# A change to a kernel

A Trainium2 kernel in Tile for eight cores. Each change is traced through the code before it is run; then its result is given, and at the end why.

## The inputs

From the reference program:

~~~python
D_MODEL = 1024
BATCH = 1
SEQ = 256
DEPTH = 2
CHUNK = 64
HEAD_DIM = 64
BLOCK_Q = 128
EPS = 1e-6
A_HEADS = 8
A_KV_HEADS = 2
WINDOW = 128
WINDOW_CHUNKS = WINDOW // CHUNK
B_HEADS = 8
C_HEADS = 8
N_BRANCHES = 3
A_Q = A_HEADS * HEAD_DIM
A_KV = A_KV_HEADS * HEAD_DIM
B_W = B_HEADS * HEAD_DIM
C_W = C_HEADS * HEAD_DIM
IN_SIZES = (A_Q, A_KV, A_KV, B_W, B_W, B_W, B_HEADS, C_W, C_W, C_W, N_BRANCHES * D_MODEL)
IN_COLS = sum(IN_SIZES)
FORGET_OFF = A_Q + 2 * A_KV + 3 * B_W
PEER_HEADS = 8
PEER_NKEYS = 128
PEER_EXPERTS = PEER_NKEYS * PEER_NKEYS
PEER_DKEY = 128
PEER_TOPK = 16
PEER_BLOCK = 128
ADA_PARTS = 6
kernel_name = "chunk_causal_hybrid_gated_mixers_peer"
_drawn_inputs = setup_float32
def setup_float32(seed: int = 0) -> dict:
    key = jax.random.key(0)
    ks = jax.random.split(key, 24)
    f32 = jnp.float32
    D, L = D_MODEL, DEPTH
    def nrm(k, shape, scale):
        return jax.random.normal(k, shape, f32) * scale
    col_scale = jnp.ones((IN_COLS,), f32).at[FORGET_OFF:FORGET_OFF + B_HEADS].set(0.1)
    return {
        'x': nrm(ks[0], (BATCH, SEQ, D), 1.0),
        'c': nrm(ks[1], (BATCH, D), 1.0),
        'w_ada': nrm(ks[2], (L, D, ADA_PARTS * D), 0.5 * D ** -0.5),
        'b_ada': nrm(ks[3], (L, ADA_PARTS * D), 0.02),
        'norm1_g': 1.0 + nrm(ks[4], (L, D), 0.02),
        'w_in': nrm(ks[5], (L, D, IN_COLS), D ** -0.5) * col_scale,
        'b_gate': nrm(ks[6], (L, N_BRANCHES, D), 0.02),
        'q_norm_a': 1.0 + nrm(ks[7], (L, HEAD_DIM), 0.02),
        'k_norm_a': 1.0 + nrm(ks[8], (L, HEAD_DIM), 0.02),
        'sinks': nrm(ks[9], (L, A_HEADS), 0.5),
        'q_norm_b': 1.0 + nrm(ks[10], (L, HEAD_DIM), 0.02),
        'k_norm_b': 1.0 + nrm(ks[11], (L, HEAD_DIM), 0.02),
        'b_forget': 2.0 + 4.0 * jax.random.uniform(ks[12], (L, B_HEADS), f32),
        'w_out_a': nrm(ks[13], (L, A_Q, D), A_Q ** -0.5),
        'w_out_b': nrm(ks[14], (L, B_W, D), B_W ** -0.5),
        'w_out_c': nrm(ks[15], (L, C_W, D), C_W ** -0.5),
        'w_out': nrm(ks[16], (L, D, D), D ** -0.5),
        'norm2_g': 1.0 + nrm(ks[17], (L, D), 0.02),
        'w_query': nrm(ks[18], (L, D, PEER_HEADS * PEER_DKEY), D ** -0.5),
        'q_norm_peer': 1.0 + nrm(ks[19], (L, PEER_DKEY), 0.02),
        'sub_keys_1': nrm(ks[20], (L, PEER_HEADS, PEER_NKEYS, PEER_DKEY // 2), (PEER_DKEY // 2) ** -0.5),
        'sub_keys_2': nrm(ks[21], (L, PEER_HEADS, PEER_NKEYS, PEER_DKEY // 2), (PEER_DKEY // 2) ** -0.5),
        'expert_u': nrm(ks[22], (L, PEER_EXPERTS, D), D ** -0.5),
        'expert_v': nrm(ks[23], (L, PEER_EXPERTS, D), 0.5),
    }
def setup_float32(seed=0):
    import zlib
    import numpy as np
    out = dict(_drawn_inputs(seed))
    spreads = {}
    factors = {'norm1_g': 5.408,
     'b_gate': 8.0,
     'q_norm_a': 8.0,
     'k_norm_a': 8.0,
     'sinks': 7.264,
     'q_norm_b': 8.0,
     'k_norm_b': 8.0,
     'norm2_g': 3.197,
     'q_norm_peer': 3.22}
    for name, (base, spread) in spreads.items():
        noise = np.random.default_rng([zlib.crc32(name.encode()), seed]).standard_normal(out[name].shape)
        drawn = base * np.exp(spread * noise) if base else spread * noise
        out[name] = jnp.asarray(drawn.astype(out[name].dtype))
    for name, factor in factors.items():
        out[name] = (out[name] * factor).astype(out[name].dtype)
    return out
def setup_inputs():
    return {k: jnp.asarray(v).astype(jnp.bfloat16) for k, v in setup_float32(0).items()}
~~~

## The kernel

This version passes the check below. Parts that the changes do not touch are left out, as marked.

~~~python
import numpy as np
import ml_dtypes
from concourse import mybir
import concourse.bass as bass
F32 = mybir.dt.float32
BF = mybir.dt.bfloat16
F16 = mybir.dt.float16
U32 = mybir.dt.uint32
AF = mybir.ActivationFunctionType
OP = mybir.AluOpType
AX = mybir.AxisListType
GROUPS = [list(range(8))]
EPS = 1e-6
D = 1024
OFF_QA, OFF_KA, OFF_VA = 0, 512, 640
OFF_QB, OFF_KB, OFF_VB, OFF_FB = 768, 1280, 1792, 2304
OFF_QC, OFF_KC, OFF_VC, OFF_GL = 2312, 2824, 3336, 3848
NEG = -1e30
def input_shard_spec():
    m8 = ("core_a", "core_b", "hbm")
    return {
        "expert_u": (None, m8, None),
        "expert_v": (None, m8, None),
        "sub_keys_1": (None, m8, None, None),
        "sub_keys_2": (None, m8, None, None),
    }
def _constants():
    bf = ml_dtypes.bfloat16
    q = np.arange(128)
    ab = np.full((8, 128, 384), NEG, np.float32)
    bm = np.full((128, 384), NEG, np.float32)
    for h in range(8):
        slope = 2.0 ** -(h + 1)
        for tb, c0, nk in ((0, 0, 128), (1, 128, 256)):
# ... lines 35 to 37 left out
            ok = (cd >= 0) & (cd < 2)
            ab[h, :, c0:c0 + nk] = np.where(ok, -slope * np.abs(qp - kp), NEG)
            bm[:, c0:c0 + nk] = np.where(kp <= qp, 0.0, NEG)
    k = np.arange(128)
# ... lines 42 to 47 left out
    triT = -(k[:, None] >= k[None, :]).astype(np.float32)
    ident = np.eye(128, dtype=np.float32)
    iota8 = np.repeat(np.arange(128, dtype=np.float32), 8)[None, :].repeat(128, 0)
    i16 = np.tile(np.arange(16, dtype=np.float32), (128, 1))
    pack = np.concatenate([ident, tri3, triT, cm, bm, i16, -np.ones((128, 128), np.float32)], 1).astype(bf)
    idx7 = np.tile(np.arange(128, dtype=np.uint32), (128, 4))
    pos = np.concatenate([
        (np.arange(4)[:, None] * 16 + np.arange(16)[None, :]).reshape(-1),
        (np.arange(4, 16)[:, None] * 16 + np.arange(3)[None, :]).reshape(-1)])
    pos = np.tile(pos.astype(np.uint32), (128, 2))
    c32 = np.concatenate([ident, triT, -np.ones((128, 128), np.float32)], 1)
    return pack, ab.astype(bf), c32, ident.astype(np.float16), iota8.astype(np.float16), np.concatenate([idx7, pos], 1).astype(np.uint32)
def kernel(tc, ins, outs):
    nc = tc.nc
    out = outs[0]
    V, S, P = nc.vector, nc.scalar, nc.tensor
    pack_np, ab_np, c32_np, id16_np, iota8_np, ints_np = _constants()
    d_pack = nc.inline_tensor(pack_np, name="cpack")
    d_ab = nc.inline_tensor(ab_np, name="cab")
    d_iota8 = nc.inline_tensor(iota8_np, name="ciota")
    d_c32 = nc.inline_tensor(c32_np, name="cc32")
    d_id16 = nc.inline_tensor(id16_np, name="cid16")
    d_ints = nc.inline_tensor(ints_np, name="cints")
    pid = nc.sync.partition_id()
    def ds(a, n):
        return bass.ds(a, n)
    import contextlib
    es = contextlib.ExitStack()
    with es:
        cst = es.enter_context(tc.sbuf_pool(name="cst", bufs=1))
        wts = es.enter_context(tc.sbuf_pool(name="wts", bufs=1))
        sb = es.enter_context(tc.sbuf_pool(name="sb", bufs=1))
        ps = es.enter_context(tc.psum_pool(name="ps", bufs=1))
        shared = {"yd0": "ya", "yd1": "yb", "yd2": "yc", "act0": "ya", "act1": "yb", "xnat": "yb",
                  "Gs0": "yc", "Gs1": "ha", "hTm": "ha", "hTlo": "gb", "ah0": "yc", "ah1": "ha", "hr0": "yc", "hr1": "hT", "Gd0": "ga", "Gd1": "gb", "wos": "gb", "wod": "yc",
                  "pos0": "oh1", "pos1": "oh1", "pod0": "sqn", "ibx": "sqn", "eq": "oh2", "wrm": "mgacc", "pod1": "qkc", "qkT": "hT", "junk": "sc", "dg0": "qT", "dg1": "sqq", "xo0": "sc", "xo1": "qkn"}
        nbuf = {"oh1": 2, "oh2": 2}
        def tl(shape, dt, tag, pool=None, bufs=None):
            t = shared.get(tag, tag)
            bufs = nbuf.get(t, bufs)
            kw = {} if bufs is None else {"bufs": bufs}
            return (pool or sb).tile(list(shape), dt, name=tag, tag=t, **kw)
        def pg(shape, dt=F32):
            return ps.tile(list(shape), dt, name="pg", tag="pg", bufs=4)
        def pu(shape, dt=F32):
            return ps.tile(list(shape), dt, name="pu", tag="pu", bufs=2)
        def pv(shape, dt=F32):
            return ps.tile(list(shape), dt, name="pv", tag="pv", bufs=2)
        def mm(o, l, r, start, stop, skip=False):
            return P.matmul(o, lhsT=l, rhs=r, start=start, stop=stop, skip_group_check=skip).ins
        ET = mybir.EngineType
        es.enter_context(tc.manual_schedule(engines={ET.PE, ET.Activation, ET.DVE, ET.SP}))
        def xchs(*parts):
            with tc.collective(replica_groups=GROUPS, shared_outs=[d for d, _, _ in parts], sems=len(parts)) as cc:
                incs = [cc.remote_dma_broadcast_einops(d, s_, remote_sem=m, **kw) for m, (d, s_, kw) in zip(cc.sems, parts)]
                for m, inc, (d, _, _) in zip(cc.sems, incs, parts):
                    cc.wait_inc(m, inc, acquire=[d])
        def xch(dst, src, **kw):
            xchs((dst, src, kw))
        bulk = []
        gate = []
        def after(i, dep):
            tc.add_manual_dep(i, dep.name, mybir.DependencyInfo(mybir.DependencyClass.Sync, mybir.DependencyReason.DATA),
                              reason="keep the rings free for the exchanges")
        def bulk_dma(lag=2, /, **kw):
            i = nc.sync.dma_start(**kw).ins
            if len(bulk) >= lag:
                after(i, bulk[-lag])
            if gate:
                after(i, gate.pop())
            bulk.append(i)
        W = [dict(), dict()]
        def load_c(l):
            w = wts.tile([128, 8, 128], BF, name="w_c", tag="w_c")
            src = ins["w_in"][l].rearrange("(k p) c -> p k c", p=128)
            bulk_dma(9 if l == 0 else 3, out=w[:, :, 0:64], in_=src[:, :, ds(pid * 64 + OFF_QC, 64)])
            bulk_dma(9 if l == 0 else 3, out=w[:, :, 64:128], in_=src[:, :, ds(pid * 64 + OFF_KC, 64)])
            return w
        def load_nat(l):
            w = wts.tile([128, 8, 449], BF, name="w_nat", tag="w_nat")
            src = ins["w_in"][l].rearrange("(k p) c -> p k c", p=128)
            kvh = nc.sync.snap(pid // 4)
            def part(lst):
                for c0, off in lst:
                    bulk_dma(9 if l == 0 else 3, out=w[:, :, c0:c0 + 64], in_=src[:, :, ds(off, 64)])
            def fb():
                nc.sync.dma_start(out=w[:, :, 256:257], in_=src[:, :, ds(pid + OFF_FB, 1)], allow_slow_non_contiguous=True)
            part(((0, pid * 64 + OFF_QA), (64, kvh * 64 + OFF_KA)))
            if l == 1:
                part(((128, pid * 64 + OFF_QB), (192, pid * 64 + OFF_KB)))
            def vals():
                fb()
                if l == 0:
                    part(((128, pid * 64 + OFF_QB), (192, pid * 64 + OFF_KB)))
                part(((257, kvh * 64 + OFF_VA), (321, pid * 64 + OFF_VB), (385, pid * 64 + OFF_VC)))
            return w, vals
        def load_gate(l):
            w = wts.tile([128, 8, 384], BF, name="w_gate", tag="w_gate")
            src = ins["w_in"][l].rearrange("(k p) c -> p k c", p=128)
            for b in (2, 1, 0):
                bulk_dma(3, out=w[:, :, b * 128:(b + 1) * 128], in_=src[:, :, ds(pid * 128 + OFF_GL + b * 1024, 128)])
            return w
        def load_abc(l):
            w = wts.tile([64, 3, 8, 128], BF, name="w_abc", tag="w_abc")
            for b, n in enumerate(("w_out_a", "w_out_b", "w_out_c")):
                bulk_dma(4, out=w[:, b], in_=ins[n][l].rearrange("(h p) c -> p h c", p=64)[:, :, ds(pid * 128, 128)])
            return w
        def load_wo(l):
            w = wts.tile([128, 1024], BF, name="w_o", tag="w_o")
            bulk_dma(3, out=w[:], in_=ins["w_out"][l][ds(pid * 128, 128), :])
            return w
        def load_wq(l):
            w = wts.tile([128, 8, 128], BF, name="w_q", tag="w_q")
            bulk_dma(3, out=w[:], in_=ins["w_query"][l].rearrange("(k p) c -> p k c", p=128)[:, :, ds(pid * 128, 128)])
            kk = wts.tile([128, 2, 64], BF, name="kk", tag="kk")
            nc.sync.dma_start(out=kk[:, 0], in_=ins["sub_keys_1"][l, 0])
            nc.sync.dma_start(out=kk[:, 1], in_=ins["sub_keys_2"][l, 0])
            return w, kk
        def load_u(l, i):
            u = wts.tile([128, 4, 1024], BF, name="u_st", tag="u_st", bufs=2)
            for q in range(2):
                e0 = 512 * i + 256 * q
                bulk_dma(out=u[:, 2 * q:2 * q + 2], in_=ins["expert_u"][l, e0:e0 + 256, :].rearrange("(a p) d -> p a d", p=128))
            W[l].setdefault("u", []).append(u)
        def load_v(l, i, qs=(0, 1)):
            if "v" not in W[l]:
                W[l]["v"] = wts.tile([128, 16, 1024], BF, name="v_w", tag="v_w")
            for q in qs:
                j = 4 * i + 2 * q
                bulk_dma(out=W[l]["v"][:, j:j + 2], in_=ins["expert_v"][l, 128 * j:128 * j + 256, :].rearrange("(a p) d -> p a d", p=128))
# ... lines 178 to 180 left out
        def load_ada(i):
            l, base, per, off = ada_spec[i]
            t = wts.tile([128, 8, 256], BF, name="ada", tag="ada", bufs=2)
            bulk_dma(3, out=t[:], in_=wada[l].rearrange("(k p) c -> p k c", p=128)[:, :, ds(pid * per + base + off, 256)])
            adas.append(t)
        S.preload_act_table_set("natural_log_exp_and_others")
        cp = tl([128, pack_np.shape[1]], BF, "cp", cst)
        c32 = tl([128, 384], F32, "c32", cst)
        vr = tl([64, 128], BF, "vr", cst)
# ... lines 190 to 193 left out
        ident = cp[:, 0:128]
# ... lines 195 to 197 left out
        bmask = cp[:, 1024:1408]
        i16 = cp[:, 1408:1424]
        nones = cp[:, 1424:1552]
        id32, tri32, no32 = c32[:, 0:128], c32[:, 128:256], c32[:, 256:384]
# ... lines 202 to 215 left out
        for i, n in enumerate(("q_norm_a", "k_norm_a", "q_norm_b", "k_norm_b")):
            nc.gpsimd.dma_start(out=vr[42 + 2 * i:44 + 2 * i, 0:64], in_=ins[n][:, :])
        def warm(n, pool=None, first=False):
            wp = (pool or pv)([128, 512])
            for _ in range(n):
                mm(wp[:], wrm[:, 0:128] if first else ident, wrm[:] if first else cp[:, 128:640], True, True)
# ... lines 222 to 236 left out
        def flush(eng=None):
            while pend:
                pend.pop(0)(eng)
        def fillp(n, pool=pu):
            for _ in range(n):
                if not fillers or fillers[0][1] >= len(W[fillers[0][0]].get("u", ())):
                    return
                assert len(pend) < 2
                fillers.pop(0)[2](pool)
        def fill(n=1):
            for _ in range(n):
                flush()
                fillp(1)
        def add_u_fillers(l, uT, idx):
            for i in idx:
                for a in range(4):
                    def f(pool, i=i, a=a):
                        u = W[l]["u"][i]
                        pt = pool([128, 8, 128], BF)
                        for k in range(8):
                            P.transpose(pt[:, k], u[:, a, k * 128:(k + 1) * 128], ident)
                        e0 = (4 * i + a) * 128
                        def ev(eng):
                            nev[0] += 1
                            (eng or (V.tensor_copy if nev[0] % 2 else S.copy))(uT[:, :, e0:e0 + 128], pt[:])
                        pend.append(ev)
                    fillers.append((l, i, f))
        sil = tl([128, 8, 2], F16, "sil", cst)
        e_c = tl([128, 8], F32, "e_c")
        S.activation(e_c[:], c_sb[:], AF.Exp, scale=-1.0)
        V.tensor_scalar(e_c[:], e_c[:], 1.0, None, OP.add)
        V.reciprocal(e_c[:], e_c[:])
        V.tensor_tensor(e_c[:], e_c[:], c_sb[:], OP.mult)
        V.tensor_copy(sil[:, :, 0], e_c[:])
        V.tensor_tensor(sil[:, :, 1], e_c[:], sil[:, :, 0], OP.subtract)
        junk = tl([128, 1024], BF, "junk")
        ss0 = tl([128, 2], F32, "ss0")
        r0 = tl([128, 2], F32, "r0")
        for b in range(2):
            S.activation(junk[:], xnat[:, b], AF.Square, accum_out=ss0[:, b:b + 1])
            S.activation(r0[:, b:b + 1], ss0[:, b:b + 1], AF.Ln, scale=1.0 / D, bias=eps_t[:])
            S.activation(r0[:, b:b + 1], r0[:, b:b + 1], AF.Exp, scale=-0.5)
        def diag(b):
            V.tensor_scalar(dg[b][:, 0], ident, r0[:, b:b + 1], None, OP.mult)
            V.scalar_tensor_tensor(dg[b][:, 1], ident, r0[:, b:b + 1], dg[b][:, 0], OP.mult, OP.subtract)
        diag(0)
        vt_p = pv([128, 64], BF)
        P.transpose(vt_p[:, 0:18], vr[0:18, :], cp[0:18, 0:18])
        vt0 = tl([128, 18], F32, "vt0", cst)
        V.tensor_copy(vt0[:], vt_p[:, 0:18])
        def matvec(i, bias, dst, pool=None):
            w = adas[i]
            p = (pool or (pu if i else pv))([128, 2, 2])
            for j in range(2):
                for k in range(8):
                    mm(p[:, j], w[:, k, j * 128:(j + 1) * 128], sil[:, k], k == 0, k == 7)
            V.tensor_tensor(dst, p[:, :, 0], bias, OP.add)
            return V.tensor_tensor(dst, p[:, :, 1], dst, OP.add)
        modA_s = tl([128, 2], F32, "modA_s", cst)
        mod_ready = matvec(0, vt0[:, 0:2], modA_s[:]).ins
        diag(1)
        pts = [(pg if kq < 2 else pu)([128, 2, 256]) for kq in range(4)]
        for b in range(2):
            for k in range(8):
                for i in range(2):
                    mm(pts[k // 2][:, k % 2, b * 128:(b + 1) * 128], xnat[:, b, k * 128:(k + 1) * 128], dg[b][:, i], k % 2 + b + i == 0, b == 1 and i == 1, True)
        warm(4, None, True)
        gate.append(mod_ready)
        nat_vals()
        nc.sync.dma_start(out=cp[:, 128:], in_=d_pack[:, 128:])
        nc.sync.dma_start(out=c32[:], in_=d_c32[:, :])
        ab = tl([128, 384], BF, "ab", cst)
        nc.sync.dma_start(out=ab[:], in_=d_ab[ds(pid, 1), :, :].rearrange("o p k -> p (o k)"))
        load_u(0, 0)
        xown = tl([32, 1024], BF, "xown", cst)
        nc.sync.dma_start(out=id16[:], in_=d_id16[:, :])
        W[0]["gate"] = load_gate(0)
        W[0]["abc"] = load_abc(0)
        W[0]["wo"] = load_wo(0)
        load_ada(1)
        W[0]["wq"], W[0]["kk"] = load_wq(0)
        modA = tl([128, 8, 2], F32, "modA", cst)
        xch(modA[:], modA_s[:], repeat="R p f -> S p R f")
        pidg = nc.gpsimd.partition_id()
        snk = tl([128, 2, 2], BF, "snk", cst)
        for l in range(2):
            nc.gpsimd.dma_start(out=snk[:, l, 0:1], in_=ins["sinks"][l:l + 1, ds(pidg, 1)].partition_broadcast(128))
            nc.gpsimd.dma_start(out=snk[:, l, 1:2], in_=ins["b_forget"][l:l + 1, ds(pidg, 1)].partition_broadcast(128))
        mA = modA[:].rearrange("p r j -> p (r j)")
        n1g = vt0[:, 2:18].rearrange("p (l k) -> p l k", l=2)
        mods = [dict(), dict()]
        a1 = tl([128, 8], F32, "a1_0", cst)
        V.scalar_tensor_tensor(a1[:], mA[:, 8:16], 1.0, n1g[:, 0], OP.add, OP.mult)
        mods[0]["a1"], mods[0]["sh1"] = a1[:], mA[:, 0:8]
        hT0 = tl([128, 8, 256], F16, "hTm")
        hT0lo = tl([128, 8, 256], F16, "hTlo")
        for kt in range(8):
            h32 = tl([128, 256], F32, "h32", bufs=4)
            hi0 = S.activation(h32[:], pts[kt // 2][:, kt % 2, :], AF.Identity, scale=mods[0]["a1"][:, kt:kt + 1], bias=mods[0]["sh1"][:, kt:kt + 1]).ins
            V.tensor_copy(hT0[:, kt, :], h32[:])
            (nc.gpsimd if kt in (2, 5) else V).tensor_tensor(hT0lo[:, kt, :], h32[:], hT0[:, kt, :], OP.subtract)
        late_in = [(xown[16 * h:16 * h + 16, :], ins["x"][0][ds(pidg * 16 + 128 * h, 16), :]) for h in range(2)]
        late_in += [(vr[34 + 3 * l:37 + 3 * l, :], ins["b_gate"][l][:, ds(pidg * 128, 128)]) for l in range(2)]
        late_in += [(vr[r:r + n, :], ins["b_ada"][l][ds(pidg * n * 128 + o, n * 128)].rearrange("(a b) -> a b", b=128))
                        for r, l, n, o in ((50, 0, 4, 2048), (54, 1, 2, 0), (56, 1, 4, 2048))]
        for o_, i_ in late_in:
            after(nc.gpsimd.dma_start(out=o_, in_=i_).ins, hi0)
        vt = tl([128, 60], F32, "vt", cst)
        n2g = vt[:, 18:34].rearrange("p (l k) -> p l k", l=2)
        nbg = tl([128, 6], F32, "nbg", cst)
        qnp = vt[:, 40:42]
        gqk = tl([64, 2, 4], F32, "gqk", cst)
        snf = tl([128, 2, 2], F32, "snf", cst)
        nsn = tl([128, 2, 2], F32, "nsn", cst)
        xT = tl([128, 8, 32], F32, "xT", cst)
        def small_vectors():
            vt_px = pu([128, 320], BF)
            vt_p2 = vt_px[:, 0:64]
            px = vt_px[:, 64:320].rearrange("p (k t) -> p k t", k=8)
            P.transpose(vt_p2[:, 0:60], vr[0:60, :], cp[0:60, 0:60])
            for k in range(8):
                P.transpose(px[:, k], xown[:, k * 128:(k + 1) * 128], cp[0:32, 0:32])
            V.tensor_copy(vt[:], vt_p2[:, 0:60])
            V.tensor_scalar(nbg[:], vt[:, 34:40], -1.0, None, OP.mult)
            for i in range(4):
                V.tensor_scalar(gqk[:, :, i], vt[0:64, 42 + 2 * i:44 + 2 * i], 0.125 if i % 2 == 0 else 1.0, None, OP.mult)
            V.tensor_copy(xT[:], px)
        mp0_s = tl([128, 4], F32, "mp0_s", cst)
        mp1_s = tl([128, 4], F32, "mp1_s", cst)
        mpB_s = tl([128, 2], F32, "mpB_s", cst)
        mpB = tl([128, 8, 2], F32, "mpB", cst)
        mp0 = tl([128, 8, 4], F32, "mp0", cst)
        mp1 = tl([128, 8, 4], F32, "mp1", cst)
        def mods_rest(l, mp):
            m = tl([128, 32], F32, "m%d" % l, cst)
            got = V.tensor_copy(m[:].rearrange("p (r j) -> p r j", j=4), mp[:]).ins
            mods[l].update(g1=m[:, 0:8], sh2=m[:, 8:16], sc2=m[:, 16:24], g2=m[:, 24:32])
            a = tl([128, 8], F32, "a2_%d" % l, cst)
            V.scalar_tensor_tensor(a[:], mods[l]["sc2"], 1.0, n2g[:, l], OP.add, OP.mult)
            mods[l]["a2"] = a[:]
            return got
        def mods1():
            mB = mpB[:].rearrange("p r j -> p (r j)")
            a = tl([128, 8], F32, "a1_1", cst)
            V.scalar_tensor_tensor(a[:], mB[:, 8:16], 1.0, n1g[:, 1], OP.add, OP.mult)
            mods[1]["a1"], mods[1]["sh1"] = a[:], mB[:, 0:8]
        def bc_t(v, n=32):
            return v.unsqueeze(2).broadcast_to([128, 8, n])
        def norm_own(a, sh, npre=2):
            sq = tl([128, 8, 32], BF, "sq")
            S.activation(sq[:], xT[:], AF.Square)
            xa = tl([128, 8, 32], F32, "xa")
            V.tensor_tensor(xa[:], xT[:], bc_t(a), OP.mult)
            flush()
            fillp(npre)
            ev = pend[:]
            del pend[:]
            p = pg([128, 32])
            for k in range(8):
                mm(p[:], ones_r[:], sq[:, k], k == 0, k == 7)
            rs = tl([128, 32], F32, "rs")
            S.activation(rs[:], p[:], AF.Ln, bias=eps_t[:])
            S.activation(rs[:], rs[:], AF.Exp, scale=-0.5)
            for e, eng in zip(ev, (V.tensor_copy, S.copy)):
                e(eng)
            fillp(2)
            V.tensor_tensor(xa[:], xa[:], rs[:].unsqueeze(1).broadcast_to([128, 8, 32]), OP.mult)
            ho = tl([128, 8, 32], F16, "ho")
            gate.append(V.tensor_tensor(ho[:], xa[:], bc_t(sh), OP.add).ins)
            return ho
        def norm_half(h, a, sh, pre=None, late=None):
            xs = xT[:, :, 16 * h:16 * h + 16]
# ... lines 409 to 412 left out
            if pre is not None:
                pre()
            p = pg([128, 16])
            for k in range(8):
                mm(p[:], ones_r[:], sq[:, k], k == 0, k == 7)
# ... lines 418 to 443 left out
        def l1_stats(b):
            if b == 0:
                L1["st"] = (tl([128, 2, 256], F32, "sqn"), tl([128, 2, 4], F32, "ssn"), tl([128, 2, 4], F32, "rsn"),
                            tl([128, 2, 4, 64], F16, "qkn"), tl([128, 2], F32, "fx"))
            sq, ss, rs, qk, fx = L1["st"]
            nat = L1["nat"][b]
            S.activation(sq[:, b], nat[:, 0:256], AF.Square)
            V.tensor_reduce(ss[:, b], sq[:, b].rearrange("p (g d) -> p g d", d=64), AX.X, OP.add)
            V.tensor_scalar(fx[:, b:b + 1], nat[:, 256:257], snf[:, 1, 1:2], None, OP.add)
        def l1_norm(b):
            sq, ss, rs, qk, fx = L1["st"]
            nat = L1["nat"][b]
            S.activation(rs[:, b], ss[:, b], AF.Ln, scale=1.0 / 64, bias=eps_t[:])
            S.activation(rs[:, b], rs[:, b], AF.Exp, scale=-0.5)
            V.tensor_tensor(qk[:, b], nat[:, 0:256].rearrange("p (g d) -> p g d", d=64),
                            rs[:, b].unsqueeze(2).broadcast_to([128, 4, 64]), OP.mult)
        def l1_val(b):
            if b == 0:
                L1["natv"] = pu([128, 2, 192])
            for k in range(8):
                mm(L1["natv"][:, b], L1["hT"][:, k, 128 * b:128 * b + 128], W[1]["nat"][:, k, 257:449], k + b == 0, k == 7, True)
        def gather_h(ho, nfill, nwarm):
            hT = tl([128, 8, 8, 32], F16, "hT")
            xch(hT[:].rearrange("p r k t -> p r (k t)"), ho[:].rearrange("p k t -> p (k t)"), repeat="R p f -> S p R f")
            flush()
            fill(nfill)
            flush()
            warm(nwarm)
            return hT
        def keys(l):
            pk = pg([128, 128], BF)
            P.transpose(pk[:], W[l]["kk"][:].rearrange("p a d -> p (a d)"), ident)
            V.tensor_copy(bds[l][0:64, 0:128], pk[0:64, :])
            V.tensor_copy(bds[l][64:128, 128:256], pk[64:128, :])
        def mixers(l, hooks):
            w = W[l]
            HT = F32 if l == 0 else F16
# ... lines 481 to 496 left out
            pz = pv([128, 384])
            mm(pz[:], ident, cmask, True, False, True)
            mm(pz[:, 0:256], qkc[:, 1, 0:128], qkc[:, 0, :], False, False, True)
            mm(pz[:, 256:384], qkc[:, 1, 128:256], qkc[:, 0, 128:256], False, False, True)
            hn = hT0 if l == 0 else hT
            natv = pu([128, 2, 192]) if l == 0 else L1["natv"]
            def val_mm(b):
                for k in range(8):
                    mm(natv[:, b], hn[:, k, 128 * b:128 * b + 128], w["nat"][:, k, 257:449], k + b == 0, k == 7, True)
# ... lines 506 to 508 left out
            if l == 0:
# ... lines 510 to 521 left out
                for b in range(2):
                    S.activation(rs[:, b], ss[:, b], AF.Ln, scale=1.0 / 64, bias=eps_t[:])
                    S.activation(rs[:, b], rs[:, b], AF.Exp, scale=-0.5)
                    V.tensor_tensor(qk[:, b], nat[b][:, 0:256].rearrange("p (g d) -> p g d", d=64),
                                    rs[:, b].unsqueeze(2).broadcast_to([128, 4, 64]), OP.mult)
            else:
                l1_norm(0)
# ... lines 529 to 532 left out
            S.activation(fa[:], fx[:], AF.Abs)
            S.activation(fa[:], fa[:], AF.Exp, scale=-1.0)
            S.activation(fa[:], fa[:], AF.Ln, bias=one_t[:])
            nx = tl([128, 2], F32, "nx")
            V.tensor_scalar(nx[:], fx[:], -1.0, 0.0, OP.mult, OP.max)
            V.tensor_tensor(nx[:], nx[:], fa[:], OP.add)
            hi = tl([128, 2], F16, "lfhi")
            V.tensor_copy(hi[:], nx[:])
            lo = tl([128, 2], F16, "lflo")
            V.tensor_tensor(lo[:], nx[:], hi[:], OP.subtract)
            lf = tl([128, 4, 128], F16, "lf")
            def lf_copy():
                V.tensor_copy(lf[:, 0:2], hi[:].unsqueeze(2).broadcast_to([128, 2, 128]))
                V.tensor_copy(lf[:, 2:4], lo[:].unsqueeze(2).broadcast_to([128, 2, 128]))
            if l == 0:
                lf_copy()
            if l == 0:
                small_vectors()
            qkT = tl([64, 4, 256], HT, "qkT")
            pqs = {}
            for i2 in (1, 0):
                pqs[i2] = pg([64, 2, 256], HT)
            pSs, nms, pes, dens, pTs = {}, {}, {}, {}, {}
            for b in (1, 0):
                pSs[b] = pg([128, 384])
                mm(pSs[b][:], ident, bmask if b else ab[:], True, False, True)
            gt = tl([128, 3, 256], F32, "gt")
            gp = [None] * 4
            def gate_mm(b, p=None, ks=range(8)):
                if p is None:
                    p = (pu if b == 1 else pv)([128, 256])
                for k in ks:
                    gp[3] = mm(p[:], w["gate"][:, k, b * 128:(b + 1) * 128], hg(k), k == 0, k == 7, True)
                return p
            def gate_act(b, p):
                S.activation(gt[:, b], p[:], AF.Exp, scale=-1.0, bias=nbg[:, 3 * l + b:3 * l + b + 1])
                S.activation(gt[:, b], gt[:, b], AF.Ln, bias=one_t[:])
                S.activation(gt[:, b], gt[:, b], AF.Exp, scale=-1.0)
            for b in range(2):
                if b and l:
                    gp[2] = gate_mm(2)
                for i2 in (1, 0):
                    for j in range(2):
                        P.transpose(pqs[i2][:, j, b * 128:(b + 1) * 128], qk[:, b, 2 * i2 + j, :], idh)
            def lf_mm():
                for i in range(2):
                    mm(pSs[1][:], lf[:, 2 * i], tri3, False, False, True)
                    mm(pSs[1][:, 256:384], lf[:, 2 * i + 1], tri3[:, 0:128], False, False, True)
            if l == 0:
                lf_mm()
            val_mm(1)
            S.activation(az[:], pz[:], AF.Abs)
            if l == 0:
                S.activation(az[:], az[:], AF.Exp, scale=-1.0)
            for i2 in (1, 0):
                V.tensor_scalar(qkT[:, 2 * i2], pqs[i2][:, 0], gqk[:, l, 2 * i2:2 * i2 + 1], None, OP.mult)
                S.activation(qkT[:, 2 * i2 + 1], pqs[i2][:, 1], AF.Copy, scale=gqk[:, l, 2 * i2 + 1:2 * i2 + 2])
                if i2 and l:
                    lf_copy()
            if l == 1:
                S.activation(az[:], az[:], AF.Exp, scale=-1.0)
            S.activation(az[:], az[:], AF.Ln, bias=one_t[:])
            lr = tl([128, 384], HT, "lr")
            vv = tl([128, 2, 192], F16, "vv")
# ... lines 597 to 599 left out
            for b in (1, 0):
                q, kx = qkT[:, 2 * b], qkT[:, 2 * b + 1]
                if b and l:
                    lf_mm()
                mm(pSs[b][:, 0:128], q[:, 0:128], kx[:, 0:128], False, False, True)
                mm(pSs[b][:, 128:384], q[:, 128:256], kx[:, 0:256], False, True, True)
            def tri_mm():
                tr_, no_ = (tri32, no32) if l == 0 else (triT, nones)
                mm(pz[:, 0:256], tr_, lr[:, 0:256], False, False, True)
                mm(pz[:, 128:256], no_, lr[:, 256:384], False, False, True)
                mm(pz[:, 256:384], tr_, lr[:, 256:384], False, True, True)
            if l == 0:
                tri_mm()
                gp[2] = gate_mm(2, None, range(0, 5))
            for b in (1, 0):
                nm = tl([128, 2], F32, "nm%d" % b)
                V.tensor_reduce(nm[:, 0:1], pSs[b][:, 0:128], AX.X, OP.max, negate=True)
                V.tensor_reduce(nm[:, 1:2], pSs[b][:, 128:384], AX.X, OP.max, negate=True)
                if b == 0:
                    V.tensor_scalar(nm[:], nm[:], nsn[:, l, 0:1], None, OP.min)
                nms[b] = nm
            if l == 1:
                V.scalar_tensor_tensor(lr[:], pz[:], 0.0, az[:], OP.max, OP.add)
                gp[1] = gate_mm(1)
                warm(2, pg)
                tri_mm()
            for b in (1, 0):
# ... lines 627 to 629 left out
                if b == 0:
                    es_ = tl([128, 2], F32, "es")
                    S.activation(es_[:], nm[:], AF.Exp, bias=snf[:, l, 0:1])
                S.activation(pe[:, 0:128], pSs[b][:, 0:128], AF.Exp, bias=nm[:, 0:1], accum_out=den[:, 0:1])
                S.activation(pe[:, 128:384], pSs[b][:, 128:384], AF.Exp, bias=nm[:, 1:2], accum_out=den[:, 1:2])
                pes[b], dens[b] = pe, den
# ... lines 636 to 638 left out
            def pv_mul(b, aT_):
                py = pg([64, 256])
                mm(py[:], vv[:, 0, b * 64:(b + 1) * 64], aT_[:, 0:256], True, False)
                mm(py[:, 128:256], vv[:, 1, b * 64:(b + 1) * 64], aT_[:, 256:384], False, True)
                return py
# ... lines 644 to 646 left out
            def out_proj(n, b):
                p = pg([128, 256])
                for r in range(8):
                    mm(p[:], w["abc"][:, b, r], yd[b][:, r], r == 0, r == 7)
                V.tensor_tensor(acc[:] if n == 0 else tmp[:], p[:], gt[:, b], OP.mult)
                if n == 1:
                    V.tensor_tensor(acc[:], acc[:], tmp[:], OP.add)
                elif n == 2:
                    nat_ = lambda a: a.rearrange("p (h s t) -> p h s t", h=2, t=16)
                    V.tensor_tensor(mg[:].rearrange("p (s h t) -> p h s t", h=2, t=16), nat_(acc[:]), nat_(tmp[:]), OP.add)
            def send(b, aT_):
                py = pv_mul(b, aT_)
                V.tensor_copy(ys[b][:], py[:])
# ... lines 660 to 666 left out
            for b in (1, 0):
                pT = pg([128, 384], F16)
                for i in range(3):
                    P.transpose(pT[:, i * 128:(i + 1) * 128], pes[b][:, i * 128:(i + 1) * 128], id16)
# ... lines 671 to 681 left out
                else:
                    fillp(1, pg if l else pu)
            send(0, pTs[0])
            if l == 0:
# ... lines 686 to 689 left out
            gp[0] = gate_mm(0)
            hooks["gp0"](gp[3])
            gate_act(1, gp[1])
            gate_act(0, gp[0])
            out_proj(0, 2)
            out_proj(1, 1)
            out_proj(2, 0)
            hooks["mg"]()
            wos = tl([128, 8, 8, 32], F16, "wos")
            for d2 in range(4):
                p = pg([128, 2, 256])
                for i in range(2):
                    dt = 2 * d2 + i
                    mm(p[:, i], w["wo"][:, dt * 128:(dt + 1) * 128], mg[:], True, True)
                src = p[:].rearrange("p i (s t) -> p s i t", t=32)
                dst = wos[:, :, 2 * d2:2 * d2 + 2, :]
                wl = (V.tensor_copy if d2 % 2 == 0 else S.copy)(dst, src).ins
            wod = tl([128, 8, 256], F16, "wod")
            xchs((wod[:], wos[:].rearrange("p s k t -> p s (k t)"), dict(rearrange="R p S f -> S p R f")), *hooks["wod"]())
            fill(0 if l == 0 else 3)
            flush()
            po = pg([128, 8, 32])
            for r in range(8):
                pl = mm(po[:].rearrange("p k t -> p (k t)"), ident, wod[:, r], r == 0, r == 7)
            hooks["po"](pl)
            return po
        def resid(po, g):
            t = tl([128, 8, 32], F32, "rt")
            V.tensor_tensor(t[:], po[:], bc_t(g), OP.mult)
            V.tensor_tensor(xT[:], xT[:], t[:], OP.add)
        def peer(l, hT, uT, mid, fin, hooks):
            w = W[l]
            bd = bds[l]
            hk = lambda k: hT[:, :, k, :]
            act = [tl([128, 8, 8, 32], F16, "act%d" % i) for i in range(2)]
            up = []
            def u_mm(j2, js=(0, 1)):
                if 0 in js:
                    up.append(pu([128, 2, 256]))
                p = up[j2]
                for j in js:
                    e0 = (2 * j2 + j) * 128
                    for k in range(8):
                        mm(p[:, j], uT[:, k, e0:e0 + 128], hk(k), k == 0, k == 7)
            def u_act(j2):
                S.activation(act[j2 // 4][:, 2 * (j2 % 4):2 * (j2 % 4) + 2].rearrange("p j r t -> p j (r t)"), up[j2][:], AF.Gelu_apprx_tanh)
            G_ = nc.gpsimd
            pq = pg([128, 256])
            for k in range(8):
                mm(pq[:], w["wq"][:, k, :], hk(k), k == 0, k == 7)
# ... lines 740 to 743 left out
            S.activation(sq[:], pq[:], AF.Square)
            psc = pg([128, 2, 256])
            for b in range(2):
                mm(psc[:, b], qT[:, b * 128:(b + 1) * 128], bd[:], True, True)
            pss = pg([128, 2])
            for b in range(2):
                mm(pss[:, b:b + 1], sq[:, b * 128:(b + 1) * 128], ones_1[:], True, True)
            rq = tl([128, 2], F32, "rq")
            S.activation(rq[:], pss[:], AF.Ln, scale=1.0 / 128, bias=eps_t[:])
            S.activation(rq[:], rq[:], AF.Exp, scale=-0.5)
            S.preload_act_table_set("gelu_apprx_tanh_and_others")
            u_mm(0, (1,))
# ... lines 756 to 771 left out
            for h in range(2):
                G_.tensor_copy(ibx[:, 2 * h:2 * h + 2], itab[:].rearrange("p (b h) a -> p h b a", h=2)[:, h].unsqueeze(3).broadcast_to([128, 2, 16, 16]))
            cd = tl([128, 2, 100], F32, "cd")
            for b in range(2):
# ... lines 776 to 784 left out
            T = tl([128, 2, 16], F32, "T16")
# ... lines 786 to 893 left out
            def reduce_half(h):
                p = pg([128, 8, 16])
                for r in range(8):
                    mm(p[:].rearrange("p k t -> p (k t)"), ident, pod[h][:, r], r == 0, r == 7)
                t = tl([128, 8, 16], F32, "rt2")
                V.tensor_tensor(t[:], p[:], bc_t(g2, 16), OP.mult)
                xh = xT[:, :, 16 * h:16 * h + 16]
                V.tensor_tensor(xh, xh, t[:], OP.add)
# ... lines 902 to 926 left out
        uTs = [None, None]
        def new_uT(l, idx):
            uTs[l] = wts.tile([128, 8, 2048], BF, name="uT", tag="uT")
            add_u_fillers(l, uTs[l], idx)
        new_uT(0, range(4))
        def mg():
            fillp(1)
            warm(1)
            flush(S.copy)
        def mg_1():
            keys(1)
            mg()
        def wod_0():
            matvec(1, vt[:, 50:52], mp0_s[:, 0:2])
            matvec(2, vt[:, 52:54], mp0_s[:, 2:4])
            fillp(1)
            warm(3)
            return [(mp0[:], mp0_s[:], dict(repeat="R p f -> S p R f"))]
        ints = tl([128, ints_np.shape[1]], U32, "ints", cst)
        iota8 = tl([128, 128, 8], F16, "iota8", cst)
        def gp0_0(i):
            gate.append(i)
            load_ada(2)
            load_u(0, 1)
        po = mixers(0, {"gp0": gp0_0, "mg": mg, "wod": wod_0, "po": lambda i: None})
# ... lines 952 to 955 left out
        ho = norm_own(mods[0]["a2"], mods[0]["sh2"])
        h2T = gather_h(ho, 1, 3)
        keys(0)
        load_u(0, 2)
        nc.sync.dma_start(out=iota8[:], in_=d_iota8[:, :].rearrange("p (i t) -> p i t", t=8))
        load_v(0, 0)
        load_u(0, 3)
        load_v(0, 1)
        def kd_0(i):
            gate.append(i)
            load_v(0, 2)
            load_v(0, 3)
        def gs0_0(i):
            gate.append(i)
            W[1]["c"] = load_c(1)
            W[1]["nat"], W[1]["vals"] = load_nat(1)
        def gs_0(i):
            gate.append(i)
            W[1]["vals"]()
        def pos0_0(i):
            gate.append(i)
            load_u(1, 0)
            load_ada(4)
            load_ada(5)
        def mv_0():
            matvec(3, vt[:, 54:56], mpB_s[:])
        def mid0(h):
            if h:
                return []
            return [(mpB[:], mpB_s[:], dict(repeat="R p f -> S p R f"))]
        def fin0(h):
            if h == 0:
                mods1()
                L1["hr0"] = norm_half(0, mods[1]["a1"], mods[1]["sh1"])
            else:
                def late():
                    matvec(4, vt[:, 56:58], mp1_s[:, 0:2])
                    matvec(5, vt[:, 58:60], mp1_s[:, 2:4], pg)
                    return [(mp1[:], mp1_s[:], dict(repeat="R p f -> S p R f"))]
                L1["hr1"] = norm_half(1, mods[1]["a1"], mods[1]["sh1"], lambda: l1_val(0), late)
                fillp(1, pv)
                fillp(1, pu)
                pend.pop(0)(S.copy)
                warm(2, pg)
                flush(V.tensor_copy)
                l1_stats(0)
                l1_half(1, L1["hr1"])
        def end0():
            l1_half(0, L1["hr0"])
            new_uT(1, range(4))
        peer(0, h2T, uTs[0], mid0, fin0, {"kd": kd_0, "gs0": gs0_0, "gs": gs_0, "pos0": pos0_0, "mv": mv_0, "end": end0})
        W[1]["gate"] = load_gate(1)
        W[1]["abc"] = load_abc(1)
        W[1]["wo"] = load_wo(1)
        load_u(1, 1)
        W[1]["wq"], W[1]["kk"] = load_wq(1)
        nop = lambda i: None
        def gp0_1(i):
            gate.append(i)
            load_u(1, 2)
        def po_1(i):
            gate.append(i)
            load_v(1, 0, (0,))
        po = mixers(1, {"gp0": gp0_1, "mg": mg_1, "wod": lambda: (), "po": po_1})
        mods_rest(1, mp1)
        resid(po, mods[1]["g1"])
        ho = norm_own(mods[1]["a2"], mods[1]["sh2"])
        h2T = gather_h(ho, 1, 3)
        load_u(1, 3)
        load_v(1, 0, (1,))
        load_v(1, 1)
        load_v(1, 2)
        def kd_1(i):
            gate.append(i)
            load_v(1, 3)
        g2b = wts.tile([128, 1024], F32, name="g2b", tag="w_gate")
        for i in range(2):
            p = pg([128, 4, 128])
            for k in range(4):
                mm(p[:, k], mods[1]["g2"][:, 4 * i + k:4 * i + k + 1].broadcast_to([128, 128]), id32, k == 0, k == 3, True)
            S.copy(g2b[:, 512 * i:512 * i + 512], p[:].rearrange("p k t -> p (k t)"))
        xhi = tl([128, 8, 32], BF, "mg")
        xlo = tl([128, 8, 32], BF, "sq")
        V.tensor_copy(xhi[:], xT[:])
        V.tensor_tensor(xlo[:], xT[:], xhi[:], OP.subtract)
        sel = tl([128, 16], F16, "sel", cst)
        with nc.allow_low_precision("zeros and ones"):
            V.tensor_reduce(sel[:], id16[:].rearrange("p (r t) -> p t r", t=16), AX.X, OP.add)
        held = []
        def last(ah, pod):
            xall = wts.tile([16, 2, 8, 1024], BF, name="xall", tag="uT")
            px = {}
            def own(h):
                px[h] = [pg([16, 512]) for i in range(2)]
                for k in range(8):
                    for i, x_ in enumerate((xhi, xlo)):
                        mm(px[h][k // 4][:, 128 * (k % 4):128 * (k % 4) + 128], x_[:, k, 16 * h:16 * h + 16], ident, k % 4 + i == 0, False, True)
            def total(h):
                xo = tl([16, 1024], BF, "xo%d" % h)
                for i in range(2):
                    mm(px[h][i][:], sel[:], pod[h][:, 512 * i:512 * i + 512], False, True, True)
                    c = (V.tensor_copy if i == 0 else S.copy)(xo[:, 512 * i:512 * i + 512], px[h][i][:]).ins
                return c, (xall[:, h], xo[:], dict(repeat="R p f -> S p R f"))
            for h in range(2):
                pos = tl([128, 1024], F16, "pos%d" % h)
                for q, c0, n in ((0, 0, 512), (1, 512, 256), (2, 768, 256)):
                    p = (pv if h == 0 else pu)([128, 512])
                    for j in range(16):
                        mm(p[:, 0:n], ah[h][:, j], W[1]["v"][:, j, c0:c0 + n], j == 0, j == 15)
                        if h == 1 and (q, j) == (0, 13):
                            own(0)
                        if h == 1 and (q, j) == (1, 2):
                            held.append(total(0)[1])
                    V.tensor_tensor(pos[:, c0:c0 + n], p[:, 0:n], g2b[:, c0:c0 + n], OP.mult)
                xchs((pod[h][:], pos[:], dict(rearrange="R (S p) f -> S (R p) f")), *held)
            own(1)
            c, part = total(1)
            xchs(part)
            return xall, c
        xall, c = peer(1, h2T, uTs[1], None, last, {"kd": kd_1, "gs0": nop, "gs": nop, "mv": lambda: None})
        ov = out[0].rearrange("(g r p) d -> g p r d", g=2, p=16)
        for h in range(2):
            o = nc.sync.dma_start(out=ov[h], in_=xall[:, h]).ins
            if h == 0:
                after(o, c)
~~~

## The check

Each version is built for the chip and then run in the instruction-level simulator with its race detector on. The run must end, and the outputs must be finite and agree with the reference within bounds. A version can fail by a data race, a semaphore race, a deadlock, NaN or inf, wrong values, a read of memory that it has not written, or a refusal by the build. The simulator fills memory that was never written with NaN and refuses most reads of bytes that still belong to an earlier tile. Tile gives a tile its slot at its first write; tiles of one tag take their slots in the order in which the code first writes them, while other ready work may be reordered; a deadlock over slots is found when the kernel is built.

## Change 1, to the kernel above

~~~diff
--- before.py
+++ after.py
@@ -79,7 +79,7 @@
         sb = es.enter_context(tc.sbuf_pool(name="sb", bufs=1))
         ps = es.enter_context(tc.psum_pool(name="ps", bufs=1))
         shared = {"yd0": "ya", "yd1": "yb", "yd2": "yc", "act0": "ya", "act1": "yb", "xnat": "yb",
-                  "Gs0": "yc", "Gs1": "ha", "hTm": "ha", "hTlo": "gb", "ah0": "yc", "ah1": "ha", "hr0": "yc", "hr1": "hT", "Gd0": "ga", "Gd1": "gb", "wos": "gb", "wod": "yc",
+                  "Gs0": "yc", "Gs1": "ha", "hTm": "ha", "hTlo": "gb", "ah0": "yc", "ah1": "ha", "hr0": "yc", "hr1": "hT", "xown": "ga", "Gd0": "ga", "Gd1": "gb", "wos": "gb", "wod": "yc",
                   "pos0": "oh1", "pos1": "oh1", "pod0": "sqn", "ibx": "sqn", "eq": "oh2", "wrm": "mgacc", "pod1": "qkc", "qkT": "hT", "junk": "sc", "dg0": "qT", "dg1": "sqq", "xo0": "sc", "xo1": "qkn"}
         nbuf = {"oh1": 2, "oh2": 2}
         def tl(shape, dt, tag, pool=None, bufs=None):
@@ -308,7 +308,11 @@
         ab = tl([128, 384], BF, "ab", cst)
         nc.sync.dma_start(out=ab[:], in_=d_ab[ds(pid, 1), :, :].rearrange("o p k -> p (o k)"))
         load_u(0, 0)
-        xown = tl([32, 1024], BF, "xown", cst)
+        xown = tl([16, 2, 1024], BF, "xown")
+        nc.sync.dma_start(out=xown[:], in_=ins["x"][0].rearrange("(h q) d -> q h d", h=2)[ds(pid * 16, 16), :, :])
+        nc.sync.dma_start(out=vr[34:40, :], in_=ins["b_gate"].rearrange("l b c -> (l b) c")[:, ds(pid * 128, 128)])
+        for r, l, n, o in ((50, 0, 4, 2048), (54, 1, 2, 0), (56, 1, 4, 2048)):
+            nc.sync.dma_start(out=vr[r:r + n, :], in_=ins["b_ada"][l][ds(pid * (n * 128) + o, n * 128)].rearrange("(a b) -> a b", b=128))
         nc.sync.dma_start(out=id16[:], in_=d_id16[:, :])
         W[0]["gate"] = load_gate(0)
         W[0]["abc"] = load_abc(0)
@@ -332,15 +336,9 @@
         hT0lo = tl([128, 8, 256], F16, "hTlo")
         for kt in range(8):
             h32 = tl([128, 256], F32, "h32", bufs=4)
-            hi0 = S.activation(h32[:], pts[kt // 2][:, kt % 2, :], AF.Identity, scale=mods[0]["a1"][:, kt:kt + 1], bias=mods[0]["sh1"][:, kt:kt + 1]).ins
+            S.activation(h32[:], pts[kt // 2][:, kt % 2, :], AF.Identity, scale=mods[0]["a1"][:, kt:kt + 1], bias=mods[0]["sh1"][:, kt:kt + 1])
             V.tensor_copy(hT0[:, kt, :], h32[:])
             (nc.gpsimd if kt in (2, 5) else V).tensor_tensor(hT0lo[:, kt, :], h32[:], hT0[:, kt, :], OP.subtract)
-        late_in = [(xown[16 * h:16 * h + 16, :], ins["x"][0][ds(pidg * 16 + 128 * h, 16), :]) for h in range(2)]
-        late_in += [(vr[34 + 3 * l:37 + 3 * l, :], ins["b_gate"][l][:, ds(pidg * 128, 128)]) for l in range(2)]
-        late_in += [(vr[r:r + n, :], ins["b_ada"][l][ds(pidg * n * 128 + o, n * 128)].rearrange("(a b) -> a b", b=128))
-                        for r, l, n, o in ((50, 0, 4, 2048), (54, 1, 2, 0), (56, 1, 4, 2048))]
-        for o_, i_ in late_in:
-            after(nc.gpsimd.dma_start(out=o_, in_=i_).ins, hi0)
         vt = tl([128, 60], F32, "vt", cst)
         n2g = vt[:, 18:34].rearrange("p (l k) -> p l k", l=2)
         nbg = tl([128, 6], F32, "nbg", cst)
@@ -355,7 +353,8 @@
             px = vt_px[:, 64:320].rearrange("p (k t) -> p k t", k=8)
             P.transpose(vt_p2[:, 0:60], vr[0:60, :], cp[0:60, 0:60])
             for k in range(8):
-                P.transpose(px[:, k], xown[:, k * 128:(k + 1) * 128], cp[0:32, 0:32])
+                for h in range(2):
+                    P.transpose(px[:, k, 16 * h:16 * h + 16], xown[:, h, k * 128:(k + 1) * 128], cp[0:16, 0:16])
             V.tensor_copy(vt[:], vt_p2[:, 0:60])
             V.tensor_scalar(nbg[:], vt[:, 34:40], -1.0, None, OP.mult)
             for i in range(4):
@@ -553,9 +552,12 @@
             for i2 in (1, 0):
                 pqs[i2] = pg([64, 2, 256], HT)
             pSs, nms, pes, dens, pTs = {}, {}, {}, {}, {}
-            for b in (1, 0):
-                pSs[b] = pg([128, 384])
-                mm(pSs[b][:], ident, bmask if b else ab[:], True, False, True)
+            def masks():
+                for b in (1, 0):
+                    pSs[b] = pg([128, 384])
+                    mm(pSs[b][:], ident, bmask if b else ab[:], True, False, True)
+            if l == 0:
+                masks()
             gt = tl([128, 3, 256], F32, "gt")
             gp = [None] * 4
             def gate_mm(b, p=None, ks=range(8)):
@@ -571,6 +573,7 @@
             for b in range(2):
                 if b and l:
                     gp[2] = gate_mm(2)
+                    masks()
                 for i2 in (1, 0):
                     for j in range(2):
                         P.transpose(pqs[i2][:, j, b * 128:(b + 1) * 128], qk[:, b, 2 * i2 + j, :], idh)
@@ -710,8 +713,9 @@
             flush()
             po = pg([128, 8, 32])
             for r in range(8):
-                pl = mm(po[:].rearrange("p k t -> p (k t)"), ident, wod[:, r], r == 0, r == 7)
-            hooks["po"](pl)
+                m_ = mm(po[:].rearrange("p k t -> p (k t)"), ident, wod[:, r], r == 0, r == 7)
+                if r == 0:
+                    hooks["po"](m_)
             return po
         def resid(po, g):
             t = tl([128, 8, 32], F32, "rt")
@@ -1015,24 +1019,23 @@
             load_u(1, 2)
         def po_1(i):
             gate.append(i)
-            load_v(1, 0, (0,))
+            load_u(1, 3)
         po = mixers(1, {"gp0": gp0_1, "mg": mg_1, "wod": lambda: (), "po": po_1})
         mods_rest(1, mp1)
+        g2p = tl([128, 2, 8], BF, "g2p", cst)
+        V.tensor_copy(g2p[:, 0], mods[1]["g2"])
+        V.tensor_tensor(g2p[:, 1], mods[1]["g2"], g2p[:, 0], OP.subtract)
         resid(po, mods[1]["g1"])
         ho = norm_own(mods[1]["a2"], mods[1]["sh2"])
-        h2T = gather_h(ho, 1, 3)
-        load_u(1, 3)
-        load_v(1, 0, (1,))
-        load_v(1, 1)
-        load_v(1, 2)
-        def kd_1(i):
-            gate.append(i)
-            load_v(1, 3)
+        h2T = gather_h(ho, 1, 0)
+        for i in range(4):
+            load_v(1, i)
         g2b = wts.tile([128, 1024], F32, name="g2b", tag="w_gate")
         for i in range(2):
             p = pg([128, 4, 128])
             for k in range(4):
-                mm(p[:, k], mods[1]["g2"][:, 4 * i + k:4 * i + k + 1].broadcast_to([128, 128]), id32, k == 0, k == 3, True)
+                for j in range(2):
+                    mm(p[:, k], g2p[:, j, 4 * i + k:4 * i + k + 1].broadcast_to([128, 128]), ident, k + j == 0, k == 3 and j == 1, True)
             S.copy(g2b[:, 512 * i:512 * i + 512], p[:].rearrange("p k t -> p (k t)"))
         xhi = tl([128, 8, 32], BF, "mg")
         xlo = tl([128, 8, 32], BF, "sq")
@@ -1072,7 +1075,7 @@
             c, part = total(1)
             xchs(part)
             return xall, c
-        xall, c = peer(1, h2T, uTs[1], None, last, {"kd": kd_1, "gs0": nop, "gs": nop, "mv": lambda: None})
+        xall, c = peer(1, h2T, uTs[1], None, last, {"kd": nop, "gs0": nop, "gs": nop, "mv": lambda: None})
         ov = out[0].rearrange("(g r p) d -> g p r d", g=2, p=16)
         for h in range(2):
             o = nc.sync.dma_start(out=ov[h], in_=xall[:, h]).ins
~~~

### Trace

1. The diff, hunk by hunk.
- `shared`: `xown` moves to tag `ga` of pool `sb`, which `Gd0` also uses.
- Prologue: `xown` becomes [16, 2, 1024] bf16. It and `vr` rows 34-39 and 50-59 are filled by SP DMAs.
- `hi0` and the seven gpsimd DMAs (`late_in`) go.
- `small_vectors`: 16 transposes of [16,128] replace 8 of [32,128].
- `mixers`: the two mask matmuls into `pSs` move, for l = 1, behind `gate_mm(2)`.
- The `po` hook fires after r = 0.
- `po_1` loads `u` 3 instead of a part of `v`; all of `load_v(1, ·)` follows the gather; `warm` gets 0; `kd` becomes `nop`.
- `g2p` (bf16 high and low parts) replaces fp32 operands in the `g2b` matmuls.

2. Are the same rows loaded? `"(h q) d -> q h d", h=2` gives q = 128, so partition p, half h holds row pid·16 + p + 128h. The old code put row pid·16 + 128h + p at partition 16h + p. For core 3, p = 0, h = 1 both give row 176. `b_gate` flattened `(l b)` puts row 3l + b at 34 + 3l + b, as before. `b_ada`: r = 50, n = 4 reads pid·512 + 2048; r = 54 reads pid·256; r = 56 reads pid·512 + 2048. Rows 50-53, 54-55 and 56-59 are filled, and 40-49 belong to other loads. Every replaced row has a writer before `vr[0:60, :]` is read. The index register is now SP's `pid`, matching the issuing queue.

3. Does losing `after(..., hi0)` remove a needed order? That dependency carries the reason "keep the rings free for the exchanges". The data edges from DMA to transposes are Tile's own. The first `vr` reader takes rows 0-17, disjoint from the new rows. No printed later line uses `hi0` or `late_in`. Only timing changes.

4. Can tag `ga` be occupied or too small? `xown` needs 2·1024·2 = 4096 bytes per partition. The size of `ga` is in left-out lines, but slots take the largest tile of a tag, and 2048 bytes leave `cst`. The last reader of `xown` is `small_vectors` in mixers 0. The printed `Gd0` alias suggests use in the left-out part of `peer`, which comes later. A `ga` user between prologue and `small_vectors` is not printed; no cycle can be shown.

5. The transposes: input [16,128], identity `cp[0:16, 0:16]`, output `px[:, k, 16h:16h+16]`, [128,16] bf16. For k = 0, h = 0 columns 0-15; k = 3, h = 1 columns 112-127; k = 7, h = 1 columns 240-255. All 256 are written. The Trainium skill's PSUM page says a 2-byte transpose writes in word pairs and never accumulates; each run is 16 elements starting at a multiple of 32 bytes (view offset 128 bytes), so every pair is an aligned word. Column 16h + t matches the later `xs = xT[:, :, 16 * h:16 * h + 16]`.

6. Does `masks()` disturb the loop variable? Its `b` is local to the nested function, so the outer `b` stays 1. For l = 0 the place is unchanged. For l = 1: b = 0 writes `pqs[1]`, `pqs[0]`; b = 1 runs `gate_mm(2)`, then masks write `pSs[1]`, `pSs[0]`, then the remaining transposes. `lf_mm` for l = 1 and the score matmuls come after this loop, so each `pSs` bank is opened by start=True first.

7. Could the changed `pg` order lock? Four tiles for four slots: previously pSs, pSs, pqs, pqs; now pqs, pqs, pSs, pSs. If the layer-1 `nat` tiles hold two slots (`l1_half` is partly left out), the masks wait for their readers, chiefly `l1_norm`. Those read `nat` and `ss` on ScalarE and VectorE and precede `qkT` evacuation; they do not need the masks. The next `pg` tile, `warm(2, pg)`, follows the `qkT` reads, which do not need it. No cycle appears.

8. Does `load_u(1, 3)` at r = 0 block SP for ever? `u_st` has 2 slots: tiles 0,1,2,3 alternate, so u 3 needs u 1 released, that is fillers 4-7 issued on PE. Printed fills before `po` in layer 1: one in the `pT` branch, one in `mg`, three from `fill(3)`: at least 5, if that branch is taken once. `norm_own` adds 2 + 2 before `ho`: indices 5, 6, 7, 8. So u 1 is finished before the gather that needs `ho`, and none of those transposes needs a later SP instruction. Index 8 reads u 2, loaded in `gp0_1`. The gate is the r = 0 matmul, already issued. In layer 0 the hook ignores its argument.

9. Can the larger `len(u)` upset `assert len(pend) < 2`? `norm_own` flushes, adds at most 2, empties `pend` into `ev`, adds at most 2; `gather_h` flushes before `fill(1)`. The largest count before a pop is 1. Left-out fills in `peer` are not visible.

10. `load_v(1, i)`, i = 0..3: j = 0, 2; 4, 6; 8, 10; 12, 14, two blocks each, covering 0-15. `"v" not in W[1]` now holds at i = 0, so the tile is made once. The slot `v_w` waits only for layer-0 readers. `last` reads it later under Tile's edges. The gate left by `norm_own` is popped by the first of these DMAs. `nop` accepts the one argument of `kd`. `warm(0)` names a tile that is never written, hence takes no slot.

11. `g2p`: mods_rest fills `g2` before the copy; element 1 is g2 minus its bf16 value. It is 32 bytes in `cst`. Stationary is a [128,128] view of step 0, moving is bf16 `ident`: both SBUF and one dtype. The skill's TensorE page allows fast weight load column steps from -1023 to 1024, so 0 is inside. Output [m, n] = Σ g2[k]·ident[k, n] = g2[n].

12. Are the accumulate flags right? `p` is 4·128·4 = 2048 bytes, one bank. k = 0, j = 0 starts and clears the bank's bits; k = 0, j = 1 adds. k = 1, j = 0 finds clear bits and overwrites, j = 1 adds; k = 3, j = 1 stops. By the skill's PSUM rule that gives high + low in every column, an error near 2^-17 of g2, far below the bf16 output's.

13. Weighing: the riskiest new access is u 3 into u 1's slot, closed by the four fillers in `norm_own` ahead of `ho`; next is `xown` in `ga`, whose other users are partly unseen. No printed line yields a race, stale read or wrong index. The forecast is a pass.

Verdict before the run: it passes the check (chance of passing: 80 in 100).

### Result

The version passed the check.

## Why change 1 passed

A near version read memory that it had not written, or went out of bounds:

~~~text
concourse.bass_interp.WorkerFailure: Worker process crashed during simulation: 1 (exit code 1), 2 (exit code 1), 3 (exit code 1), 4 (exit code 1), 5 (exit code 1), 6 (exit code 1), 7 (exit code 1), 8 (exit code 1)
Worker 1 raised ValueError: xown_265: access pattern [[16384, 2], [1, 16384]] at element offset 0, with 2-byte elements, spans bytes [0, 32768) of each partition, counted from the tensor's first byte there, but the tensor's bytes there are [0, 2048). On trn2 a run past the end does not wrap into the next partition: it lands on whatever is allocated after the tensor in the same one. Keep the access inside the tensor, or allocate one tensor that covers the whole range
[cut]
~~~

From that version to this one:

~~~diff
--- before.py
+++ after.py
@@ -80,5 +80,5 @@
         ps = es.enter_context(tc.psum_pool(name="ps", bufs=1))
         shared = {"yd0": "ya", "yd1": "yb", "yd2": "yc", "act0": "ya", "act1": "yb", "xnat": "yb",
-                  "Gs0": "yc", "Gs1": "ha", "hTm": "ha", "hTlo": "gb", "ah0": "yc", "ah1": "ha", "hr0": "yc", "hr1": "hT", "Gd0": "ga", "Gd1": "gb", "wos": "gb", "wod": "yc",
+                  "Gs0": "yc", "Gs1": "ha", "hTm": "ha", "hTlo": "gb", "ah0": "yc", "ah1": "ha", "hr0": "yc", "hr1": "hT", "xown": "ga", "Gd0": "ga", "Gd1": "gb", "wos": "gb", "wod": "yc",
                   "pos0": "oh1", "pos1": "oh1", "pod0": "sqn", "ibx": "sqn", "eq": "oh2", "wrm": "mgacc", "pod1": "qkc", "qkT": "hT", "junk": "sc", "dg0": "qT", "dg1": "sqq", "xo0": "sc", "xo1": "qkn"}
         nbuf = {"oh1": 2, "oh2": 2}
@@ -309,6 +309,6 @@
         nc.sync.dma_start(out=ab[:], in_=d_ab[ds(pid, 1), :, :].rearrange("o p k -> p (o k)"))
         load_u(0, 0)
-        xown = tl([32, 1024], BF, "xown", cst)
-        nc.sync.dma_start(out=xown[:].rearrange("(h t) d -> h t d", h=2), in_=ins["x"][0].rearrange("(h q) d -> h q d", h=2)[:, ds(pid * 16, 16), :])
+        xown = tl([16, 2, 1024], BF, "xown")
+        nc.sync.dma_start(out=xown[:], in_=ins["x"][0].rearrange("(h q) d -> q h d", h=2)[ds(pid * 16, 16), :, :])
         nc.sync.dma_start(out=vr[34:40, :], in_=ins["b_gate"].rearrange("l b c -> (l b) c")[:, ds(pid * 128, 128)])
         for r, l, n, o in ((50, 0, 4, 2048), (54, 1, 2, 0), (56, 1, 4, 2048)):
@@ -354,5 +354,6 @@
             P.transpose(vt_p2[:, 0:60], vr[0:60, :], cp[0:60, 0:60])
             for k in range(8):
-                P.transpose(px[:, k], xown[:, k * 128:(k + 1) * 128], cp[0:32, 0:32])
+                for h in range(2):
+                    P.transpose(px[:, k, 16 * h:16 * h + 16], xown[:, h, k * 128:(k + 1) * 128], cp[0:16, 0:16])
             V.tensor_copy(vt[:], vt_p2[:, 0:60])
             V.tensor_scalar(nbg[:], vt[:, 34:40], -1.0, None, OP.mult)
~~~

The easiest place to break was the one SP load that fills `xown` with two groups of 16 rows of `x`.

The near version kept `xown` as `[32, 1024]` and wrote it through `xown[:].rearrange("(h t) d -> h t d", h=2)`. That puts h in dim 0, with a step of 16 rows (16·1024 = 16384 elements), and leaves t, which walks partitions, in a later dim. The message prints that pattern with t and d merged into one run, `[[16384, 2], [1, 16384]]`: 16384 two-byte elements are a run of 32768 bytes in a partition where the tensor has 2048.

The rule comes from the message and from the Trainium skill's DMA page: in SBUF the partition comes from dim 0 alone, and a run past a row's end does not wrap. The skill says such a DMA builds and runs but mis-addresses; the simulator refuses it.

Here `xown = tl([16, 2, 1024], BF, "xown")` puts h in the free dimension: 16 partitions of 2·1024·2 = 4096 bytes. The regrouping `"(h q) d -> q h d"` is on the DRAM side, and `out=xown[:]` stays inside the tile.

The readers match: `xown[:, h, k * 128:(k + 1) * 128]` starts at partition 0 for both h, and writes columns `16 * h:16 * h + 16`, so `xT` keeps its token order.

The trace in hindsight. The forecast was right. One detail of step 8 is off: its indices 5 to 8 leave out the two fills in `fin0`, `fillp(1, pv)` and `fillp(1, pu)`, which take layer-1 fillers before mixers 1, so the fillers in `norm_own` have higher indices. More fills before `ho` only strengthen its conclusion that `u` 1 is finished by then. Steps 2 and 5 carry it: they prove the row mapping (core 3, p = 0, h = 1 gives row 176) and the 256 transposed columns. Yet no step asks whether the SBUF side of the load takes its partitions from dim 0, which is where the near version broke; step 13 names the `u` 3 slot as the riskiest access instead.

Step 4 (other users of `ga`), step 7 (the `nat` slots) and step 8 (the fill count, "if that branch is taken once") rested partly on left-out lines. The pass settles that these gave no deadlock or stale read in the simulator. It settles nothing about the chip.

To carry over. When one DMA replaces several that fill different partition groups of an SBUF tile, write its SBUF access pattern as [step, count] and check that dim 0 alone walks partitions and the later dims stay within the tile's bytes per partition; do the regrouping on the DRAM side.
